# Transformer block with adaptive norms, mixed attention heads, gated FFN, final norm

A Trainium2 kernel in Tile, and a series of changes to it. Each change is traced through the code, then its result is given.

The kernel runs one block on 512 tokens of width 2048, as projections, attention, output projection, gated FFN and final norm, and builds its large products from three matmuls over high and low float32r parts. A `Stream` named `ms` holds one ordered item list: weight items are loaded and split ahead of use, while items with a `use` function, such as the `ada_w` pieces that accumulate on VectorE, run where they stand in the list. `main_items` places one piece at a time beside the weights of the eleven `PROJ` groups (`RATIOS` has one entry per group), of `OUT_GROUPS` and of the FFN; at `j == 3` of a chunk a pending `finish` for the chunk before is called. Attention is cut into generator steps that `Pump` interleaves with the projection matmuls. Semaphores between engines and DMAs follow from the order in which the code accesses each tile, and slots of one tag are given out in the order of first writes.

## The inputs

The reference program's inputs, by name, type and shape:

~~~text
x: float32 [1, 512, 2048]
c: float32 [1, 2048]
ada_w: float32 [1, 2048, 12288]
ada_b: float32 [1, 12288]
norm_mix_g: float32 [1, 2048]
norm_ffn_g: float32 [1, 2048]
w_in: float32 [1, 2048, 5919]
fox_f_bias: float32 [1, 7]
nsa_cmp_w1: float32 [1, 2, 2048, 64]
nsa_cmp_w2: float32 [1, 2, 64, 64]
nsa_cmp_pos: float32 [1, 2, 32, 64]
diff_lambda: float32 [1, 4, 64]
diff_subln_g: float32 [1, 128]
w_out: float32 [1, 2048, 2048]
ffn_w_gate: float32 [1, 2048, 5632]
ffn_w_up: float32 [1, 2048, 5632]
ffn_w_down: float32 [1, 5632, 2048]
final_norm_g: float32 [2048]
~~~

## The kernel

This version passes the check below. Parts that the changes do not touch are left out, as marked.

~~~python
import math
from collections import deque
from contextlib import ExitStack
import numpy as np
import concourse.bass as bass
import concourse.tile as tile
from concourse import mybir
from concourse._compat import with_exitstack
from concourse.masks import make_identity
F32 = mybir.dt.float32
F32R = mybir.dt.float32r
AF = mybir.ActivationFunctionType
OP = mybir.AluOpType
AX = mybir.AxisListType
S, D, DFF, NIN = 512, 2048, 5632, 5919
KT = D // 128
TB = S // 128
HD = 64
EPS = 1e-6
NEG = -1e30
FOX_Q, FOX_K, FOX_V, FOX_F = 0, 448, 896, 1344
NSA_Q, CMP_K, GATE = 1351, 1863, 2631
DIL_Q, DIL_K, DIL_V = 2655, 3231, 3807
DIFF_Q, DIFF_K, DIFF_V = 4383, 4895, 5407
NSA_SLOPE = [float(np.float32(2.0 ** (-8.0 * h / 8))) for h in range(1, 9)]
DIL_SLOPE = [float(np.float32(2.0 ** (-8.0 * h / 9))) for h in range(1, 10)]
DIFF_SLOPE = [float(np.float32(2.0 ** (-8.0 * h / 4))) for h in range(1, 5)]
LAM_INIT = 0.8 - 0.6 * math.exp(-0.0)
class Stream:
    def __init__(self, nc, pool, raw_bufs, split_bufs):
        self.nc, self.pool = nc, pool
        self.items, self.loaded, self.his, self.los, self.pos = [], 0, 0, 0, 0
        self.rb, self.sb, self.high, self.low = raw_bufs, split_bufs, deque(), deque()
    def add(self, nk, ncol, parts, views=None, patch=None, use=None, keep=False):
        self.items.append(dict(nk=nk, ncol=ncol, parts=parts, views=views, patch=patch, use=use, keep=keep))
    def load(self, n):
        nc = self.nc
        while self.loaded < min(n, len(self.items)):
            it = self.items[self.loaded]
            raw = self.pool.tile([128, 512], F32, name="wraw", tag="wraw", bufs=self.rb)
            for r0, src in it.get("rows", ()):
                nc.sync.dma_start(raw[r0:r0 + 64], src)
            dst = raw[:, 0:it["nk"] * it["ncol"]].rearrange("p (k c) -> p k c", k=it["nk"])
            for c0, w, src in it["parts"]:
                nc.sync.dma_start(dst[:, :, c0:c0 + w], src)
            it["raw"] = raw
            self.loaded += 1
    def split_hi(self, n):
        nc = self.nc
        while self.his < min(n, len(self.items)):
            it = self.items[self.his]
            self.load(self.his + 1)
            if it["use"]:
                it["high"], it["low"] = it["use"](it["raw"]) or (None, None)
                if it["high"]:
                    self.high.append(it["high"])
            else:
                it["hi"] = self.pool.tile([128, 512], F32R, name="whi", tag="whi", bufs=self.sb)
                w = it["nk"] * it["ncol"]
                for of, to in it["views"] or [(lambda t: t[:, 0:w],) * 2]:
                    nc.scalar.copy(to(it["hi"]), of(it["raw"]))
                if it["patch"]:
# ... lines 63 to 66 left out
    def split_lo(self, n):
        nc = self.nc
        self.split_hi(n)
        while self.los < min(n, len(self.items)):
# ... lines 71 to 77 left out
            else:
                while self.low:
                    self.low.popleft()()
                it["lo"] = self.pool.tile([128, 512], F32R, name="wlo", tag="wlo", bufs=self.sb)
                w = it["nk"] * it["ncol"]
                for of, to in it["views"] or [(lambda t: t[:, 0:w],) * 2]:
                    nc.vector.tensor_tensor(to(it["lo"]), of(raw), to(it["hi"]).bitcast(F32), OP.subtract)
                if it["patch"]:
# ... lines 86 to 88 left out
    def get(self):
        while True:
            it = self.items[self.pos]
            self.split_lo(self.pos + 1)
            self.pos += 1
            if not it["use"]:
                return it.pop("hi"), it.pop("lo"), it["nk"], it["ncol"]
    def ahead(self):
        n, p, q = 0, self.pos, self.pos
        while p < len(self.items) and n < self.sb - 2:
            if not self.items[p]["use"]:
                n, q = n + 1, p
            p += 1
        self.split_lo(q)
        self.split_hi(p)
class Pump:
    def __init__(self, width, held, base):
        self.width, self.held, self.base = width, held, base
        self.waiting, self.active, self.chain = deque(), [], deque(maxlen=6)
        self.now, self.credit, self.n, self.ended, self.turned = 0.0, 0.0, 0, {0}, 0.0
    def add(self, prep, steps, after=0, chained=False, wait=0.0, early=0):
        self.n += 1
        u = dict(prep=prep, steps=steps, n=self.n, after=after, chained=chained, wait=wait, done=0, due=0.0)
        self.waiting.insert(max(0, len(self.waiting) - early), u)
        return self.n
    def prepare(self, n):
        for u in list(self.waiting)[0:n]:
            if u["prep"]:
                u["prep"]()
                u["prep"], u["due"] = None, self.now + u["wait"]
    def may(self, u, due):
        if due and u["due"] > self.now:
            return False
        if u["chained"]:
            c = list(self.chain)
            if u in c:
                c = c[0:c.index(u)]
            if c and (c[-1]["done"] <= u["done"] or due and u["done"] == 0 and c[-1]["done"] == 1 and c[-1]["due"] > self.now):
                return False
            for start, end, n in self.held:
                if u["done"] == start and sum(1 for v in c if start < v["done"] <= end) >= n:
                    return False
        return True
    def more(self):
        return any(u["chained"] for u in self.waiting)
    def step(self, due=False):
        self.prepare(3)
        for u in self.active:
            if self.may(u, due):
                break
        else:
            for u in self.waiting:
                if u["chained"] or u["after"] in self.ended:
                    break
            else:
                u = None
            if not u or len(self.active) >= self.width or u["after"] not in self.ended or not self.may(u, due):
                return bool(self.active) and not due and self.force()
            self.waiting.remove(u)
            self.active.append(u)
            if u["chained"]:
                self.chain.append(u)
        self.go(u)
        return True
    def force(self):
        raise RuntimeError("attention's steps wait for each other")
    def go(self, u):
        try:
            cost, wait = next(u["steps"])
        except StopIteration as e:
            cost, wait = e.value
            self.active.remove(u)
            self.ended.add(u["n"])
        u["done"] += 1
        if u["n"] in self.ended:
            u["done"] = 99
        self.now += cost
        u["due"] = self.now + wait
        self.credit -= cost + self.base
    def run(self, us, ratio, most=1.5):
        self.now += us
        self.credit = min(self.credit + us * ratio, most)
        while self.credit > 0 and self.step(True):
            pass
    def until(self, n):
        while n not in self.ended and self.step():
            pass
    def drain(self):
        while self.step():
            pass
BASE = 0.5
EARLY = 2
GAP = 1.0
WAIT, DWAIT = 2, 3
CMPW = (4.0, 4.0)
TURN = 1.5
RATIOS = [1.4] * 11
TAIL_RATIO = 1.1
DIRECT = 10
FOX_DIL = [("f0", "f1"), ("f2", "f3"), ("f4", "f5"), ("f6", "d2"), ("d0", "d1"), ("d3", "d4"), ("d6", "d7"), ("d5", "d8")]
def _cols(which, head):
    base = {"qf": FOX_Q, "kf": FOX_K, "vf": FOX_V, "qd": DIL_Q, "kd": DIL_K, "vd": DIL_V}[which + head[0]]
    return (HD, base + HD * int(head[1]))
PROJ = [([("k", 0), ("k", 1), ("k", 2)], [(384, FOX_K)]), ([("v", 0), ("v", 1), ("v", 2)], [(384, FOX_V)])]
# ... lines 193 to 195 left out
EARLY_K = 14
OUT_GROUPS = [(0, 3, 0, EARLY_K), (3, 2, 0, EARLY_K), (0, 3, EARLY_K, KT), (3, 2, EARLY_K, KT), (5, 3, 0, KT), (8, 4, 0, KT),
              (12, 4, 0, KT)]
FFN_CHUNKS = [range(4 * i, min(4 * i + 4, DFF // 256)) for i in range(6)]
FFN_ORDER = []
# ... lines 201 to 206 left out
def block_kernel(ctx: ExitStack, tc: tile.TileContext, a, out):
# ... lines 208 to 211 left out
    const = ctx.enter_context(tc.tile_pool(name="const", bufs=1))
    dram = ctx.enter_context(tc.tile_pool(name="dram", bufs=1, space=bass.MemoryType.DRAM))
    psum = ctx.enter_context(tc.tile_pool(name="psum", bufs=1, space=bass.MemoryType.PSUM))
    main = ctx.enter_context(tc.tile_pool(name="main", bufs=1))
    ms = Stream(nc, main, 7, 6)
    before_ffn = ctx.enter_context(ExitStack())
    qk_pool = before_ffn.enter_context(tc.tile_pool(name="qk", bufs=1))
    def bank(tag, bufs=1):
        return psum.tile([128, 512], F32, name="ps_" + tag, tag=tag, bufs=bufs)
    def acc_bank():
        return bank("acc", 3)
    def mm(o, l, r, start, stop):
        nc.tensor.matmul(o, l, r, start=start, stop=stop)
    def mm3(o, lh, ll, rh, rl, first, last):
        mm(o, lh, rh, first, False)
        mm(o, lh, rl, False, False)
        mm(o, ll, rh, False, last)
    def rows(src, r0, nk, c0, ncol, ld):
        return bass.AP(tensor=src.tensor, offset=src.offset + r0 * ld + c0,
                       ap=[[ld, 128], [128 * ld, nk], [1, ncol]])
    ident = const.tile([128, 128], F32, name="ident")
    make_identity(nc, ident)
    ones = const.tile([128, 128], F32, name="ones")
    nc.vector.memset(ones, 1.0)
    esel = const.tile([128, 2], F32, name="esel")
# ... lines 237 to 240 left out
    start_pool = early.enter_context(tc.tile_pool(name="start", bufs=1))
    def uv_tile(pool):
        return pool.tile([128, S], F32, name="uv", tag="uv", bufs=2)
# ... lines 244 to 247 left out
    QK_BUFS = 14
    def qk_tile(dt=F32):
        return qk_pool.tile([128, S], dt, name="qk", tag="qk", bufs=QK_BUFS)
    ADA_BUFS = 6
    def ada_tile():
        return start_pool.tile([128, 4, 256], F32, name="adar", tag="adar", bufs=ADA_BUFS)
# ... lines 254 to 263 left out
    wf = const.tile([128, KT, 7], F32, name="wf")
    nc.gpsimd.dma_start(wf, rows(w_in, 0, KT, FOX_F, 7, NIN))
    fb = const.tile([128, 7], F32, name="fb")
    nc.gpsimd.dma_start(fb, a["fox_f_bias"][0:1, :].to_broadcast([128, 7]))
    nc.scalar.dma_start(lv, a["diff_lambda"])
    gsub = const.tile([128, 1], F32, name="gsub")
    nc.gpsimd.dma_start(gsub, a["diff_subln_g"].rearrange("l p -> p l"))
    def iota(t, pattern, base, cm):
        nc.gpsimd.iota(t, pattern=pattern, base=base, channel_multiplier=cm,
                       allow_small_or_imprecise_dtypes=True)
    def keep(t, pattern, base, cm, fill):
        nc.gpsimd.affine_select(t, t, pattern=pattern, compare_op=OP.is_ge, fill=fill, base=base,
                                channel_multiplier=cm)
    tri = const.tile([128, 128], F32, name="tri")
    nc.gpsimd.memset(tri, 0.0)
    keep(tri, [[-1, 128]], 0, 1, NEG)
    triu = const.tile([128, 128], F32, name="triu")
    nc.gpsimd.memset(triu, 1.0)
    keep(triu, [[1, 128]], 0, -1, 0.0)
    Tc = const.tile([128, TB, 32], F32, name="Tc")
    iota(Tc, [[-1024, TB], [128, 32]], 248, -8)
    keep(Tc, [[128, TB], [-16, 32]], -31, 1, NEG)
    rv = const.tile([128, TB], F32, name="rv")
    nc.gpsimd.memset(rv, 1.0)
    keep(rv[:, 0:1], [[0, 1]], -31, 1, 0.0)
    ccol = const.tile([128, 16], F32, name="ccol")
    vcol = const.tile([128, 128], F32, name="vcol")
    b1p = const.tile([128, 2, 16], F32, name="b1p")
    A1 = const.tile([128, 16], F32, name="A1")
    H1 = const.tile([128, 16], F32, name="H1")
    G1 = const.tile([128, 16], F32, name="G1")
    A2 = const.tile([128, 16], F32, name="A2")
    H2 = const.tile([128, 16], F32, name="H2")
    ls = const.tile([1, 4], F32, name="ls")
# ... lines 298 to 309 left out
    def columns_turned():
        pb = bank("pt", 2)
        nc.tensor.transpose(pb[:, 0:16], ce, ident[0:16, 0:16])
        nc.vector.tensor_copy(ccol, pb[:, 0:16])
        pb = bank("pt", 2)
        nc.tensor.transpose(pb[:, 0:128], vecs, ident)
        mm(pb[:, 128:130], ones[0:1, :], ls[:, 2:4], True, True)
        nc.vector.tensor_copy(vcol, pb[:, 0:128])
        nc.vector.tensor_copy(nlam, pb[:, 128:129])
    nlam = const.tile([128, 1], F32, name="nlam")
    ada_r = []
    def ada_load():
        n = len(ada_r)
        if n < 64:
            kp, sec, jq = n // 8, 1 - n % 2, (n % 8) // 2
            t = ada_tile()
            nc.sync.dma_start(t, rows(ada_w, 512 * jq, 4, sec * D + 256 * kp, 256, 6 * D))
            ada_r.append(t)
    for _ in range(ADA_BUFS - 1):
        ada_load()
    xT = start_pool.tile([128, KT, S], F32, name="xT")
    xTd = [dram.tile([128, S], F32, name=f"xTd{k}") for k in range(KT)]
    ssq = const.tile([128, TB, 4], F32, name="ssq")
    rs1 = const.tile([128, TB], F32, name="rs1")
# ... lines 334 to 353 left out
    def rstd_of(ss, n):
        nc.vector.tensor_scalar(ss, ss, 1.0 / n, EPS, op0=OP.mult, op1=OP.add)
        nc.scalar.activation(ss, ss, AF.Sqrt)
        nc.vector.reciprocal(ss, ss)
    rb = start_pool.tile([128, S], F32, name="rb")
    uh = [None] * KT
    ul = [None] * KT
    def u_tiles(k):
        uh[k] = main.tile([128, S], F32R, name="uh", tag="uh", bufs=KT)
        ul[k] = main.tile([128, S], F32R, name="ul", tag="ul", bufs=KT)
    def u_hi(pool, k, src, rb, A, H):
        u_tiles(k)
        v = uv_tile(pool)
        nc.vector.scalar_tensor_tensor(v, src, A[:, k:k + 1], rb, op0=OP.mult, op1=OP.mult)
        nc.scalar.activation(uh[k], v, AF.Identity, bias=H[:, k:k + 1])
        return lambda: nc.vector.scalar_tensor_tensor(ul[k], v, H[:, k:k + 1], uh[k].bitcast(F32), op0=OP.add,
                                                      op1=OP.subtract)
    def ada_do(kp):
        pb = bank("pv")
        pb2 = bank("sc", 2) if kp == 0 else None
        ac = start_pool.tile([128, 256], F32, name="ac", tag="ac", bufs=1)
# ... lines 375 to 391 left out
        R = start_pool.tile([128, 256], F32, name="R", tag="R", bufs=1)
# ... lines 393 to 406 left out
    mixd = [dram.tile([128, S], F32, name=f"mixd{i}") for i in range(16)]
    cumd = dram.tile([8, S], F32, name="cumd")
    wdd = dram.tile([9, S], F32, name="wdd")
    G2 = {}
    mh, ml = [None] * 16, [None] * 16
    def ada_chunks():
        late = []
        def piece(sec, q, j, box):
            def use(raw):
                if j == 0:
                    box["acc"] = const.tile([128, 512], F32, name="aacc", tag="aacc", bufs=2)
                    nc.vector.tensor_scalar(box["acc"], raw, ccol[:, 0:1], None, op0=OP.mult)
                else:
                    nc.vector.scalar_tensor_tensor(box["acc"], raw, ccol[:, j:j + 1], box["acc"], op0=OP.mult, op1=OP.add)
                if j == 3 and late:
                    late.pop()()
                if j == 15:
                    late.append(lambda: finish(sec, q, box["acc"]))
            return use
# ... lines 426 to 442 left out
        for sec in (2, 3, 4, 5):
            for q in range(4):
                box = {}
                for j in range(16):
                    yield lambda sec=sec, q=q, j=j, box=box: ms.add(
                        1, 512, [(0, 512, rows(ada_w, 128 * j, 1, sec * D + 512 * q, 512, 6 * D))],
                        use=piece(sec, q, j, box))
        yield lambda: ms.add(1, 512, [], use=lambda raw: late.pop()())
    spare = [lambda: bank("pt", 2)]
    ada_more = ada_chunks()
    def add_ada(n):
        for _ in range(n):
            f = next(ada_more, None)
            if f:
                f()
    def mix_use(k):
        def use(raw):
            mh[k] = main.tile([128, S], F32R, name="uh", tag="uh", bufs=KT)
            ml[k] = main.tile([128, S], F32R, name="ul", tag="ul", bufs=KT)
# ... lines 462 to 464 left out
            def high():
                nc.scalar.copy(mh[k], raw)
            def low():
                nc.vector.tensor_tensor(ml[k], raw, mh[k].bitcast(F32), OP.subtract)
            if 7 <= k < 12:
                return high, low
# ... lines 471 to 474 left out
    def mix_items(k):
        if 7 <= k < 12:
            r = (2 * k - 15, 2 * k - 14)
            ms.add(1, 512, [], use=mix_w.append, keep=True)
            ms.items[-1]["rows"] = [(64 * i, wdd[h:h + 1, :].to_broadcast([64, S])) for i, h in enumerate(r) if h >= 0]
        ms.add(1, 512, [(0, 512, mixd[k][:, None, :])], use=mix_use(k), keep=7 <= k < 12)
    def main_items():
        n = 0
        for names, cols in PROJ:
            for k in range(KT):
                c0, ps = 0, []
                for w, c in cols:
                    ps.append((c0, w, rows(w_in, 128 * k, 1, c, w, NIN)))
                    c0 += w
                ms.add(1, 384, ps)
                add_ada(k % 8 < 6)
                while names is PROJ[-1][0] and n < k - 5:
                    mix_items(n)
                    n += 1
        for d0, nd, ka, kb in OUT_GROUPS:
            for k in range(ka, kb):
                ms.add(1, 128 * nd, [(0, 128 * nd, rows(a["w_out"], 128 * k, 1, 128 * d0, 128 * nd, D))])
                while n < min(12, k + 11):
                    mix_items(n)
                    n += 1
                add_ada(d0 != 5 or k > 6)
        for chunk in FFN_ORDER:
            if chunk[0] == "gu":
                for k in range(KT):
                    ms.add(1, 512, [(0, 256, rows(a["ffn_w_gate"], 128 * k, 1, 256 * chunk[1], 256, DFF)),
                                    (256, 256, rows(a["ffn_w_up"], 128 * k, 1, 256 * chunk[1], 256, DFF))])
                    add_ada(chunk[1] > 0)
            else:
                for dc in range(4):
                    for f in chunk[1]:
                        ms.add(1, 512, [(0, 512, rows(a["ffn_w_down"], 128 * f, 1, 512 * dc, 512, D))])
    def f_patch(k):
        def patch(hi, lo):
            if lo is None:
                nc.scalar.copy(hi[:, 280:287], wf[:, k, :])
                return
            nc.vector.tensor_tensor(lo[:, 280:287], wf[:, k, :], hi[:, 280:287].bitcast(F32), OP.subtract)
        return patch
    def start_banks():
        return [acc_bank() for _ in range(3)] + [bank("sc", 2), bank("sc", 2), bank("pt", 2), bank("pt", 2)]
    by_group = [(lambda t: t.rearrange("p (s t c) -> p t s c", s=2, t=4),
                 lambda t: t.rearrange("p (t s c) -> p t s c", s=2, t=4))]
    order = [(1, k) for k in range(8)] + [(2, k) for k in range(8)] + [(1, k) for k in range(8, 16)] + \
            [(2, k) for k in range(8, 16)]
# ... lines 524 to 532 left out
    RING_ORDER = {1: (6, 3, 5, 0, 1, 2, 4), 2: (0, 1, 4, 2, 5, 3, 6)}
# ... lines 534 to 541 left out
    def ada_step():
        while plan and plan[0][0] <= slot[0]:
            next(plan.popleft()[1])
        slot[0] += 1
# ... lines 546 to 551 left out
    dg = uv_tile(start_pool).rearrange("p (t c) -> p t c", t=TB)
    nc.vector.tensor_tensor(dg, ident[:, None, :].to_broadcast([128, TB, 128]),
                            rs1[:, :, None].to_broadcast([128, TB, 128]), OP.mult)
    mm(pb, ones, dg.rearrange("p t c -> p (t c)"), True, True)
    nc.scalar.copy(rb, pb)
# ... lines 557 to 592 left out
    att = att_stack.enter_context(tc.tile_pool(name="att", bufs=1))
    cmp_k, cmp_v, slc_k, slc_vT, win_k, win_vT, gfT = part[1]
    nsa_q, fox_q = part[2][0:4], part[2][4:7]
    T8 = att.tile([128, 512], F32, name="T8")
    iota(T8, [[8, 512]], -8 * 384, -8)
    keep(T8, [[-1, 512]], 384, 1, NEG)
    T0 = att.tile([128, 256], F32, name="T0")
# ... lines 600 to 602 left out
    T1 = att.tile([128, 128], F32, name="T1")
    iota(T1, [[32, 128]], 0, -32)
    keep(T1, [[-1, 128]], 0, 1, NEG)
    T2 = att.tile([128, 128], F32, name="T2")
# ... lines 607 to 610 left out
    def att_tile(tag, bufs, shape=(128, 512)):
        return att.tile(list(shape), F32, name="at_" + tag, tag=tag, bufs=bufs)
    def v_tile():
        return att_tile("v", 5)
    def b_tile():
        return att_tile("b", 4)
    def stage_tile():
        return att_tile("stage", 2)
# ... lines 619 to 672 left out
    def cost_of(n):
        return 0.43 * max(n, 256) / 512 if n > 128 else 0.22
    def plain_score(q, k, s, cols, keys):
        r = slice(64 * s, 64 * s + 64)
        return lambda o: mm(o, q()[r, cols], k()[r, keys], True, True)
    def split_score(d, kk, lo, s, cols, keys):
        def go(o):
            mm(o, d()[s][:, cols], kk()[s][:, keys], True, False)
            mm(o, lo()[s][:, cols], kk()[s][:, keys], False, True)
        return go
    def split_keys(k, kk):
        for s in range(2):
            r, t = slice(64 * s, 64 * s + 64), slice(64 - 64 * s, 128 - 64 * s)
            kk.append(qk_tile(F32R))
            nc.scalar.copy(kk[s][r], k[r])
            nc.vector.tensor_tensor(kk[s][t], k[r], kk[s][r].bitcast(F32), OP.subtract)
            yield 0, GAP
    def twice_queries(q, d):
        for s in range(2):
            d.append(qk_tile(F32R))
            for t in range(2):
                nc.scalar.copy(d[s][64 * t:64 * t + 64], q[64 * s:64 * s + 64])
            yield 0, GAP
    low = [[att.tile([128, S], F32R, name=f"lo{i}{s}") for s in range(2)] for i in range(2)]
# ... lines 697 to 699 left out
    def low_queries(q, d):
        lo = low.pop(0)
        low.append(lo)
        for s in range(2):
            r = slice(64 * s, 64 * s + 64)
            nc.vector.tensor_tensor(lo[s][r], q[r], d[s][r].bitcast(F32), OP.subtract)
        return lo
# ... lines 707 to 720 left out
    def prep_once(f):
        done = []
        def g():
            if not done:
                done.append(1)
                f()
        return g
    G = att_tile("G", 1, (128, TB, 24))
# ... lines 729 to 772 left out
    def turn(src, dst):
        while pump.now < pump.turned:
            yield 0, pump.turned - pump.now
        pb = bank("pt", 2)
        for j in range(TB):
            nc.tensor.transpose(pb[:, 128 * j:128 * j + 128], src[:, 128 * j:128 * j + 128], ident)
        nc.vector.tensor_copy(dst, pb)
        pump.turned = pump.now + TURN
        yield from ()
        return 0.44, 0
# ... lines 783 to 900 left out
    def split_nsa_keys():
        for b, k in enumerate((slc_k, win_k)):
            kks[b] = []
            yield from split_keys(k, kks[b])
        ds[0] = []
        yield from twice_queries(nsa_q[0], ds[0])
        return 0, 0
    pump.add(None, split_nsa_keys(), compressed)
    cmp_end = pump.add(None, cmp_attention(), compressed)
    def split_nsa_queries(t):
        while t == 0 and len(ds.get(t, ())) < 2:
            yield 0, GAP
        if t not in ds:
            ds[t] = []
            yield from twice_queries(nsa_q[t], ds[t])
        los[t] = low_queries(nsa_q[t], ds[t])
        yield 0, 1.5
        return 0, 0
    def alibi(slopes, T):
        tiles = []
        def prep():
            for sl in slopes:
                t = b_tile()
                n = T.shape[-1]
                nc.gpsimd.tensor_scalar(t[:, 0:n], T, sl, None, op0=OP.mult)
                tiles.append(t)
        return tiles, prep_once(prep)
# ... lines 928 to 939 left out
                def extra(o, t=t, cols=cols):
                    for s in range(2):
                        mm(o[64 * s:64 * s + 64, cols], vc4[32 * t:32 * t + 32, s, :], pTc[32 * t:32 * t + 32, s, cols],
                           False, True)
# ... lines 944 to 950 left out
    pd = {(w, p): dram.tile([128, S], F32, name=f"pd_{w}{p}") for w in "qkv" for p in range(8 + DIRECT - 7)}
    PERM = (None, 4, 16)
    def order_of(p, half):
        if p >= 8 or FOX_DIL[p][half][0] == "f":
            return 0
        return int(FOX_DIL[p][half][1]) // 3
    def permuted(eng, dst, src, g):
        if g == 0:
            eng(dst, src)
        else:
            eng(dst.rearrange("p (r m) -> p r m", r=PERM[g]), src.rearrange("p (m r) -> p r m", r=PERM[g]))
    def keep_tile(key, pb):
        t = att_tile("kt", 3)
        g = [order_of(key[1], s) for s in range(2)]
        if g[0] == g[1]:
            permuted(nc.scalar.copy, t, pb, g[0])
        else:
            for s in range(2):
                r = slice(64 * s, 64 * s + 64)
                permuted(nc.scalar.copy, t[r], pb[r], g[s])
        nc.gpsimd.dma_start(pd[key], t)
    dmx = att_tile("dmx", 1, (128, 9, TB))
    dzz = att_tile("dzz", 1, (128, 9, TB))
    def fetch(p, box):
        def prep():
            for w in "vkq":
                box[w] = qk_tile()
                nc.gpsimd.dma_start(box[w], pd[w, p])
        return prep_once(prep)
    def turn_box(box, split, first=None, wait=5.0, last=WAIT):
        if first:
            first()
            yield 0, wait
        box["vn"] = v_tile()
        yield from turn(box["v"], box["vn"])
# ... lines 986 to 993 left out
    def score_of(box, split, s, cols, keys):
        if split:
            return split_score(lambda: box["d"], lambda: box["kk"], lambda: box["lo"], s, cols, keys)
        return plain_score(lambda: box["q"], lambda: box["k"], s, cols, keys)
    def add_pair(p):
        box, pv = {}, {}
        split = p < 5
        turned = pump.add(fetch(p, box) if p else None, turn_box(box, split, None if p else fetch(p, box)), wait=5.0,
                          early=EARLY if p else 0)
        heads = [(h[0], int(h[1])) for h in FOX_DIL[p]]
        C = [None, None]
        for i in range(TB):
            cols = slice(128 * i, 128 * i + 128)
            subs, bs, save = [], [None, None], []
            def prep(i=i, bs=bs):
                for s, (kind, h) in enumerate(heads):
                    if kind == "f":
                        if C[s] is None:
                            C[s] = att_tile("c", 2)
                            nc.sync.dma_start(C[s], cumd[h:h + 1, :].to_broadcast([128, S]))
                        n = 128 * (i + 1)
                        t = b_tile()
                        nc.gpsimd.tensor_scalar(t[:, 0:n], C[s][:, 0:n], cq8[:, i, h:h + 1], None, op0=OP.add)
                        nc.gpsimd.tensor_tensor(t[:, n - 128:n], t[:, n - 128:n], tri, OP.add)
                        bs[s] = t
                    else:
                        if C[s] is None:
                            T = (T0, T1, T2)[h // 3]
                            C[s] = b_tile()
                            nc.gpsimd.tensor_scalar(C[s][:, 0:T.shape[-1]], T, DIL_SLOPE[h], None, op0=OP.mult)
                        bs[s] = C[s]
            for s, (kind, h) in enumerate(heads):
                if kind == "f":
                    k0, c0 = 0, 0
                elif h < 3:
# ... lines 1029 to 1032 left out
                n = 128 * (i + 1 - k0)
                subs.append(dict(score=score_of(box, split, s, cols, slice(128 * k0, 128 * (i + 1))), n=n, half=s,
                                 cost=cost_of(n),
                                 bias=lambda s=s, bs=bs, c0=c0, n=n: bs[s][:, c0:c0 + n],
                                 v=lambda j, s=s, k0=k0: box["vn"][:, 128 * (k0 + j) + 64 * s:128 * (k0 + j) + 64 * s + 64]))
                if kind == "d":
                    save.append((s, h, i))
            fin = None
            if i == TB - 1:
                fin = lambda o: store_heads(o, [(s, h if k == "f" else 15 + h, order_of(p, s))
                                                for s, (k, h) in enumerate(heads)])
            pump.add(prep_once(prep), unit(subs, pv, cols, fin=fin, save=save), turned, True, 2.0)
        return pump.n
    def dil_weights():
        def turned(src, g):
            pb = bank("pt", 2)
            for b in range(TB):
                nc.tensor.transpose(pb[0:3, 128 * b:128 * b + 128], src[:, 3 * g:3 * g + 3, b], ident)
            if g == 0:
                return pb[0:3], lambda t: t[0:3]
            r = (None, 4, 16)[g]
            return pb[0:3].rearrange("p (r m) -> p r m", r=r), lambda t: t[0:3].rearrange("p (m r) -> p r m", r=r)
        rm = []
        for g in range(3):
# ... lines 1057 to 1075 left out
        for g in range(3):
            nc.vector.tensor_tensor(rm[g][0:3], rm[g][0:3], top[0:3], OP.mult)
            nc.gpsimd.dma_start(wdd[3 * g:3 * g + 3, :], rm[g][0:3])
        return 0, 0
    projected, mraw = [], {}
    def diff_units(h, box):
# ... lines 1082 to 1085 left out
        else:
            turned = pump.add(fetch(8 + h, box), turn_box(box, True, last=DWAIT), wait=7.0, early=EARLY)
        def one(i):
            n = 128 * (i + 1)
# ... lines 1090 to 1150 left out
        return pump.add(None, norm(), last)
    def weights_still(bk, rh, rl, ntile, done, ratio, want=None, ks=(0, KT)):
        for k in range(*ks):
            if want:
                want(k)
            hi, lo, _, _ = ms.get()
            for n in range(ntile):
                b = slice(128 * n, 128 * n + 128)
                mm3(bk[n], hi[:, b], lo[:, b], rh[k], rl[k], k == 0, k == KT - 1)
                if n == 0:
                    ms.ahead()
                if k == KT - 1:
                    done(n, bk[n])
                pump.run(0.65, ratio, 3.0 if k == KT - 1 else 1.5)
    def data_still(bk, lh, ll, ks, done, by_tile):
        def one(t, n, hi, lo):
            b = slice(128 * t, 128 * t + 128)
            mm3(bk[t], lh[ks[n]][:, b], ll[ks[n]][:, b], hi, lo, n == 0, n == len(ks) - 1)
            if t == 0 and not by_tile:
                ms.ahead()
            if n == len(ks) - 1:
                done(t, bk[t])
# ... lines 1173 to 1182 left out
    for p in range(3):
        nc.sync.dma_start(pd["q", p], fox_q[p])
    diff_end = [0] * 4
    def attend(g):
        if g == 1:
            for p in range(3):
                add_pair(p)
        elif 2 <= g < 7:
            add_pair(g + 1)
            if g == 6:
                dilw.append(pump.add(None, dil_weights(), pump.n))
        elif 7 <= g < DIRECT:
            diff_end[g - 7] = diff_units(g - 7, {})
    def keep_diff(box, w, pb):
        box[w] = att_tile("kt", 3)
        nc.scalar.copy(box[w], pb)
    dilw = []
    for g, (keys, _) in enumerate(PROJ):
        box = {}
        weights_still([acc_bank() for _ in range(3)], uh, ul, 3,
                      lambda n, pb: keep_diff(box, keys[n][0], pb) if g >= DIRECT else keep_tile(keys[n], pb), RATIOS[g],
                      want=lambda k: attend(g - 1) if k == 5 else None)
        if g >= DIRECT:
            diff_end[g - 7] = diff_units(g - 7, box)
# ... lines 1207 to 1209 left out
    def mix_late(step):
        for i in range(4):
            if i not in mraw and (i < 2 or mraw.get(i - 2) == 0):
                if step >= (8 + i if i < 2 else 2 * EARLY_K):
                    pump.until(diff_end[i])
                if diff_end[i] and diff_end[i] in pump.ended:
                    t = att_tile("c", 2)
                    nc.gpsimd.dma_start(t, mixd[12 + i])
                    mraw[i] = (t, step)
            if mraw.get(i) and step >= min(mraw[i][1] + 3, 2 * EARLY_K):
                mix_use(12 + i)(mraw[i][0])[1]()
                mraw[i] = 0
    held = [acc_bank() for _ in range(3)]
    weights_still(held, mh, ml, 3, None, TAIL_RATIO, want=mix_late, ks=(0, EARLY_K))
    while pump.more():
        pump.step()
    held += [bank("sc", 2), bank("sc", 2)]
    weights_still(held[3:5], mh, ml, 2, None, TAIL_RATIO, want=lambda k: mix_late(EARLY_K + k), ks=(0, EARLY_K))
    while mraw.get(3) != 0:
        mix_late(2 * EARLY_K)
    pump.drain()
    before_ffn.close()
    ffn = ctx.enter_context(tc.tile_pool(name="ffn", bufs=1))
    nat = ffn.tile([128, TB, D], F32, name="nat")
    g2b = ffn.tile([128, D], F32, name="g2b")
    G2["g2"] = g2b
    ht_stack = ExitStack()
    htp = ht_stack.enter_context(tc.tile_pool(name="ht", bufs=1))
    rb2 = htp.tile([128, S], F32, name="rb2")
    sacc = htp.tile([128, S], F32, name="sacc")
    hT = [htp.tile([128, S], F32, name=f"hT{d}") for d in range(KT)]
    for d in range(KT):
        nc.gpsimd.dma_start(hT[d], xTd[d])
    nc.gpsimd.dma_start(g2b, ada_b[0:1, 5 * D:6 * D].to_broadcast([128, D]))
    turn_no = [0]
    def next_four():
        turn_no[0] += 1
        if turn_no[0] % 2:
            spare[0] = acc_bank
            return [bank("sc", 2), bank("sc", 2), bank("pt", 2), bank("pt", 2)]
        spare[0] = lambda: bank("sc", 2)
        return [acc_bank(), acc_bank(), acc_bank(), bank("pv")]
    def out_done(d0):
        def done(n, pb):
            d = d0 + n
            nc.vector.scalar_tensor_tensor(hT[d], pb, G1[:, d:d + 1], hT[d], op0=OP.mult, op1=OP.add)
            if sqs:
                sq = sqs.pop()
                nc.vector.tensor_tensor(sacc, sacc, sq, OP.add)
            if d == 0:
                nc.scalar.activation(sacc, hT[d], AF.Square)
                return
            sqs.append(ffn.tile([128, S], F32, name="tmp", tag="tmp", bufs=4))
            nc.scalar.activation(sqs[0], hT[d], AF.Square)
            if d == KT - 1:
                nc.scalar.activation(rb2[:, 0:1], ones[:, 0:1], AF.Sqrt)
        return done
    sqs = []
    def natural(t, g):
        pb = spare[0]()
        for j in range(4):
            nc.tensor.transpose(pb[:, 128 * j:128 * j + 128], hT[4 * g + j][:, 128 * t:128 * t + 128], ident)
        nc.scalar.copy(nat[:, t, 512 * g:512 * g + 512], pb)
        yield from ()
        return 0.44, 0
    def first_out(k):
        if k == 4:
            for n in range(5):
                out_done(0)(n, held[n])
    for bk, part in ((held[0:3], OUT_GROUPS[2]), (held[3:5], OUT_GROUPS[3])):
        weights_still(bk, mh, ml, len(bk), lambda n, pb: None, 0, ks=part[2:4])
    turned = 0
    for d0, nd, _, _ in OUT_GROUPS[4:]:
        if d0 == 5:
            spare[0] = lambda: bank("sc", 2)
            bk = [bank("pt", 2), bank("pt", 2), bank("pv")]
        else:
            bk = next_four()
        weights_still(bk, mh, ml, nd, out_done(d0), 0.4, want=first_out if d0 == 5 else None)
        pump.drain()
        while 4 * turned + 4 <= d0 + nd < KT:
            for t in range(TB):
                pump.add(None, natural(t, turned))
            turned += 1
    turn_no[0] = 0
    rs2 = htp.tile([128, TB], F32, name="rs2")
    dg2 = uv_tile(htp).rearrange("p (t c) -> p t c", t=TB)
    pb = bank("pt", 2)
    for t in range(TB):
        b = slice(128 * t, 128 * t + 128)
        mm(pb[:, 2 * t:2 * t + 2], sacc[:, b], ones[:, 0:2], True, False)
        mm(pb[:, 2 * t:2 * t + 2], sqs[0][:, b], ones[:, 0:2], False, True)
    nc.vector.tensor_copy(rs2, pb[:, 0:2 * TB:2])
    rstd_of(rs2, D)
    nc.vector.tensor_tensor(dg2, ident[:, None, :].to_broadcast([128, TB, 128]),
                            rs2[:, :, None].to_broadcast([128, TB, 128]), OP.mult)
    spare[0] = acc_bank
    for t in range(TB):
        pump.add(None, natural(t, turned))
    pump.step()
    pump.step()
    pbr = bank("pt", 2)
    mm(pbr, ones, dg2.rearrange("p t c -> p (t c)"), True, True)
    second = {0: u_hi(htp, 0, hT[0], pbr, A2, H2)}
    nc.scalar.copy(rb2, pbr)
    second[0]()
    second[1] = u_hi(htp, 1, hT[1], rb2, A2, H2)
    pump.drain()
    def u_next(k):
        if k + 2 < KT:
            second[k + 2] = u_hi(htp, k + 2, hT[k + 2], rb2, A2, H2)
        if k + 1 < KT:
            second[k + 1]()
    hid = {}
    hid_pool = [None]
    def gu_done(p, bk):
        def done(n, pb):
            if n < 2:
                return
            i = n - 2
            s = ffn.tile([128, S], F32, name="tmp", tag="tmp", bufs=4)
            nc.scalar.activation(s, bk[i], AF.Silu)
            nc.vector.tensor_tensor(s, s, pb, OP.mult)
            h = hid_pool[0].tile([128, S], F32R, name="hh", tag="hh", bufs=10)
            l = hid_pool[0].tile([128, S], F32R, name="hl", tag="hl", bufs=10)
            nc.scalar.copy(h, s)
            nc.vector.tensor_tensor(l, s, h.bitcast(F32), OP.subtract)
            hid[2 * p + i] = (h, l)
        return done
    gfb = []
    fss = ffn.tile([128, TB, 4], F32, name="fss")
    frs = ffn.tile([128, TB], F32, name="frs")
    def final_root(t):
        r = frs[:, t:t + 1]
        nc.vector.tensor_reduce(r, fss[:, t, :], axis=AX.X, op=OP.add)
        nc.vector.tensor_scalar(r, r, 1.0 / D, EPS, op0=OP.mult, op1=OP.add)
        nc.scalar.activation(r, r, AF.Sqrt)
    def final_out(t):
        r = frs[:, t:t + 1]
        nc.vector.reciprocal(r, r)
        for q in (1, 0):
            c2 = slice(1024 * q, 1024 * q + 1024)
            if q:
                nc.vector.tensor_scalar(nat[:, t, c2], nat[:, t, c2], r, None, op0=OP.mult)
            else:
                nc.scalar.activation(nat[:, t, c2], nat[:, t, c2], AF.Copy, scale=r)
            (nc.sync if q or t < TB - 1 else nc.scalar).dma_start(out[0, 128 * t:128 * t + 128, c2], nat[:, t, c2])
    def down_done(dc, last):
        def done(t, pb):
            cs = slice(512 * dc, 512 * dc + 512)
            if last and dc == 3 and t:
                final_root(t - 1)
            s = ffn.tile([128, S], F32, name="tmp", tag="tmp", bufs=4)
            nc.vector.tensor_tensor(s, pb, g2b[:, cs], OP.mult)
            nc.vector.tensor_tensor(nat[:, t, cs], nat[:, t, cs], s, OP.add)
            if last:
                j = ffn.tile([128, S], F32, name="tmp", tag="tmp", bufs=4)
                nc.scalar.activation(j, nat[:, t, cs], AF.Square, accum_out=fss[:, t, dc:dc + 1])
                nc.gpsimd.tensor_tensor(nat[:, t, cs], nat[:, t, cs], gfb[dc], OP.mult)
                if dc == 3:
                    if t:
                        final_out(t - 1)
                    if t == TB - 1:
                        final_root(t)
                        final_out(t)
        return done
    for step in FFN_ORDER:
        if step[0] == "gu":
            bk = next_four()
            done = gu_done(step[1], bk)
            if hid_pool[0] is None:
                kept = []
                weights_still(bk, uh, ul, 4, lambda n, pb: kept.append((n, pb)), 0, want=u_next)
                ht_stack.close()
                hid_pool[0] = ctx.enter_context(tc.tile_pool(name="hid", bufs=1))
                for n, pb in kept:
                    done(n, pb)
            else:
                weights_still(bk, uh, ul, 4, done, 0)
        else:
            hh = {f: hid[f][0] for f in step[1]}
            hl = {f: hid[f][1] for f in step[1]}
            if step[2]:
                for dc in range(4):
                    gfb.append(main.tile([128, S], F32, name="gfb", tag="uh", bufs=KT))
# ... lines 1395 to 1399 left out
_INS = ['x', 'c', 'ada_w', 'ada_b', 'norm_mix_g', 'norm_ffn_g', 'w_in', 'fox_f_bias', 'nsa_cmp_w1', 'nsa_cmp_w2',
        'nsa_cmp_pos', 'diff_lambda', 'diff_subln_g', 'w_out', 'ffn_w_gate', 'ffn_w_up', 'ffn_w_down', 'final_norm_g']
def kernel(**inputs):
# ... lines 1403 to 1406 left out
    for name in _INS:
        v = np.ascontiguousarray(inputs[name])
        arrays[f"in_{name}_dram"] = v
        aps[name] = nc.dram_tensor(f"in_{name}_dram", v.shape, mybir.dt.from_np(v.dtype), kind="ExternalInput").ap()
    out = nc.dram_tensor("out_0_dram", (1, S, D), F32, kind="ExternalOutput").ap()
# ... lines 1412 to 1416 left out
~~~

## The check

Each version is built for the chip and then run in the instruction-level simulator with its race detector on. The run must end, and the outputs must be finite and agree with the reference within bounds. A version can fail by a data race (a PSUM bank conflict among them), a semaphore race, a deadlock, NaN or inf, wrong values, a read of memory that it has not written, or a refusal by the build. The simulator fills memory that was never written with NaN and refuses most reads of bytes that still belong to an earlier tile. Tile gives a tile its slot at its first write; tiles of one tag take their slots in the order in which the code first writes them, while other ready work may be reordered; a deadlock over slots is found when the kernel is built.

## Change 1, to the kernel above

~~~diff
--- before.py
+++ after.py
@@ -1238,9 +1238,10 @@
     rb2 = htp.tile([128, S], F32, name="rb2")
     sacc = htp.tile([128, S], F32, name="sacc")
     hT = [htp.tile([128, S], F32, name=f"hT{d}") for d in range(KT)]
-    for d in range(KT):
-        nc.gpsimd.dma_start(hT[d], xTd[d])
-    nc.gpsimd.dma_start(g2b, ada_b[0:1, 5 * D:6 * D].to_broadcast([128, D]))
+    def load_hT(ds):
+        for d in ds:
+            nc.gpsimd.dma_start(hT[d], xTd[d])
+    load_hT(range(5))
     turn_no = [0]
     def next_four():
         turn_no[0] += 1
~~~

The loads of `hT` from `xTd` move into a helper, `load_hT`, which is called once with `range(5)`, and the DMA that fills `g2b` from `ada_b` is taken out. Two things are to be checked: whether every `hT[d]` that `out_done` reads has been written by then, and whether `g2b` holds its slice of `ada_b` before anything reads it.

`load_hT` is called once, and `range(5)` fills `hT[0]` to `hT[4]`, where the removed loop filled all `KT` = 16. At `k == 4` of the group with `d0 == 5`, `first_out` calls `out_done(0)(n, held[n])` for `n` = 0 to 4, and those reads are covered.

At `k == KT - 1` of that group, `weights_still` calls `done(n, bk[n])` with `n` = 0, so `d` is 5, and `nc.vector.scalar_tensor_tensor(hT[d], pb, G1[:, d:d + 1], hT[d], op0=OP.mult, op1=OP.add)` takes `hT[5]` as an input. That tile has had no load. `htp` is opened after `before_ffn.close()`, so its bytes are still those of an earlier tile, and the read is refused. On a chip the residual would be garbage.

`g2b` has lost its load as well. `finish` for `sec` 5 first runs at piece 211, counted from 0. `main_items` lists 132 pieces beside `PROJ` and 73 beside `OUT_GROUPS`, 205 in all, so that access falls in the FFN loop, and `hT[5]` is met first.

Verdict: it reads memory that it has not written, or goes out of bounds.

Result: the version read memory that it had not written, or went out of bounds.

~~~text
RuntimeError: Attempt to read data for sbuf tensor hT5_10061 (id: 1902) accessed memory that's potentially conflicting with
  - at_kt_9294 (line 612, id: 1721)
  - at_kt_9299 (line 612, id: 1722)
~~~

## Change 2, to the kernel above

~~~diff
--- before.py
+++ after.py
@@ -487,7 +487,7 @@
                     ps.append((c0, w, rows(w_in, 128 * k, 1, c, w, NIN)))
                     c0 += w
                 ms.add(1, 384, ps)
-                add_ada(k % 8 < 6)
+                add_ada(names is not PROJ[-1][0] and k % 8 < 7)
                 while names is PROJ[-1][0] and n < k - 5:
                     mix_items(n)
                     n += 1
@@ -1010,7 +1010,7 @@
                     if kind == "f":
                         if C[s] is None:
                             C[s] = att_tile("c", 2)
-                            nc.sync.dma_start(C[s], cumd[h:h + 1, :].to_broadcast([128, S]))
+                            nc.scalar.dma_start(C[s], cumd[h:h + 1, :].to_broadcast([128, S]))
                         n = 128 * (i + 1)
                         t = b_tile()
                         nc.gpsimd.tensor_scalar(t[:, 0:n], C[s][:, 0:n], cq8[:, i, h:h + 1], None, op0=OP.add)
@@ -1238,9 +1238,10 @@
     rb2 = htp.tile([128, S], F32, name="rb2")
     sacc = htp.tile([128, S], F32, name="sacc")
     hT = [htp.tile([128, S], F32, name=f"hT{d}") for d in range(KT)]
-    for d in range(KT):
-        nc.gpsimd.dma_start(hT[d], xTd[d])
-    nc.gpsimd.dma_start(g2b, ada_b[0:1, 5 * D:6 * D].to_broadcast([128, D]))
+    def load_hT(ds):
+        for d in ds:
+            nc.gpsimd.dma_start(hT[d], xTd[d])
+    load_hT(range(5))
     turn_no = [0]
     def next_four():
         turn_no[0] += 1
@@ -1272,8 +1273,10 @@
         nc.scalar.copy(nat[:, t, 512 * g:512 * g + 512], pb)
         yield from ()
         return 0.44, 0
-    def first_out(k):
-        if k == 4:
+    def before_out(d0, nd, k):
+        if k == 2:
+            load_hT(range(d0, d0 + nd))
+        if k == 4 and d0 == 5:
             for n in range(5):
                 out_done(0)(n, held[n])
     for bk, part in ((held[0:3], OUT_GROUPS[2]), (held[3:5], OUT_GROUPS[3])):
@@ -1285,7 +1288,7 @@
             bk = [bank("pt", 2), bank("pt", 2), bank("pv")]
         else:
             bk = next_four()
-        weights_still(bk, mh, ml, nd, out_done(d0), 0.4, want=first_out if d0 == 5 else None)
+        weights_still(bk, mh, ml, nd, out_done(d0), 0.4, want=lambda k: before_out(d0, nd, k))
         pump.drain()
         while 4 * turned + 4 <= d0 + nd < KT:
             for t in range(TB):
@@ -1320,6 +1323,7 @@
             second[k + 2] = u_hi(htp, k + 2, hT[k + 2], rb2, A2, H2)
         if k + 1 < KT:
             second[k + 1]()
+    nc.gpsimd.dma_start(g2b, ada_b[0:1, 5 * D:6 * D].to_broadcast([128, D]))
     hid = {}
     hid_pool = [None]
     def gu_done(p, bk):
~~~

The change re-paces `add_ada` over `PROJ`, issues the `cumd` broadcasts from the scalar queue, splits the `hT` loads between an early `load_hT` call and `before_out`, and places the `g2b` load after `u_next`. Two things are to be checked: whether `load_hT` fills each `hT[d]` before `out_done` reads it, and whether the `g2b` load precedes every access that `finish` makes through `G2["g2"]`.

`load_hT(range(5))` fills `hT[0]` to `hT[4]`, which `out_done(0)` reads at `k == 4` of the group with `d0 == 5`. `weights_still` calls `want(k)` at the top of each trip, so `before_out` loads tiles 5 to 7, 8 to 11 and 12 to 15 at `k == 2` of their groups, and `done` reads them at `k` = 15. All 16 are written first.

The pieces of sections 2 to 4 number 192, so `sec` 5, `q` 1, `j` 3 is piece 211, and its `late.pop()()` runs `finish` for `sec` 5, `q` 0. `PROJ` now lists 10 · 14 = 140 pieces, and `OUT_GROUPS` lists 14 + 14 + 2 + 2 + 9 + 16 = 57 before its last group, which holds 197 to 212.

Piece 211 therefore stands between the weights of `k` = 14 and `k` = 15 there, and `get()` passes it inside the loop over `OUT_GROUPS[4:]`. The `g2b` load comes after that loop, behind `u_next`. `finish` adds onto a `g2b` that nothing has filled, in reused bytes, and the later load would also erase its columns.

Verdict: it reads memory that it has not written, or goes out of bounds.

Result: the version read memory that it had not written, or went out of bounds.

~~~text
RuntimeError: Attempt to read data for sbuf tensor g2b_10081 (id: 1902) accessed memory that's potentially conflicting with
  - lo00_2162 (line 696, id: 407)
~~~

## Change 3, to the kernel above

~~~diff
--- before.py
+++ after.py
@@ -487,7 +487,7 @@
                     ps.append((c0, w, rows(w_in, 128 * k, 1, c, w, NIN)))
                     c0 += w
                 ms.add(1, 384, ps)
-                add_ada(k % 8 < 6)
+                add_ada(names is not PROJ[-1][0] and k % 8 < 7)
                 while names is PROJ[-1][0] and n < k - 5:
                     mix_items(n)
                     n += 1
@@ -1238,9 +1238,10 @@
     rb2 = htp.tile([128, S], F32, name="rb2")
     sacc = htp.tile([128, S], F32, name="sacc")
     hT = [htp.tile([128, S], F32, name=f"hT{d}") for d in range(KT)]
-    for d in range(KT):
-        nc.gpsimd.dma_start(hT[d], xTd[d])
-    nc.gpsimd.dma_start(g2b, ada_b[0:1, 5 * D:6 * D].to_broadcast([128, D]))
+    def load_hT(ds):
+        for d in ds:
+            nc.gpsimd.dma_start(hT[d], xTd[d])
+    load_hT(range(5))
     turn_no = [0]
     def next_four():
         turn_no[0] += 1
@@ -1272,8 +1273,12 @@
         nc.scalar.copy(nat[:, t, 512 * g:512 * g + 512], pb)
         yield from ()
         return 0.44, 0
-    def first_out(k):
-        if k == 4:
+    def before_out(d0, nd, k):
+        if k == 2:
+            load_hT(range(d0, d0 + nd))
+            if d0 == 8:
+                nc.gpsimd.dma_start(g2b, ada_b[0:1, 5 * D:6 * D].to_broadcast([128, D]))
+        if k == 4 and d0 == 5:
             for n in range(5):
                 out_done(0)(n, held[n])
     for bk, part in ((held[0:3], OUT_GROUPS[2]), (held[3:5], OUT_GROUPS[3])):
@@ -1285,7 +1290,7 @@
             bk = [bank("pt", 2), bank("pt", 2), bank("pv")]
         else:
             bk = next_four()
-        weights_still(bk, mh, ml, nd, out_done(d0), 0.4, want=first_out if d0 == 5 else None)
+        weights_still(bk, mh, ml, nd, out_done(d0), 0.4, want=lambda k: before_out(d0, nd, k))
         pump.drain()
         while 4 * turned + 4 <= d0 + nd < KT:
             for t in range(TB):
~~~

The change re-paces `add_ada` over `PROJ`, loads the first five `hT` tiles early and the others from `before_out`, and issues the `g2b` load there when `d0 == 8`. Two things are to be checked: whether the `g2b` load precedes every access that `finish` makes through `G2["g2"]`, and whether `load_hT` fills each `hT[d]` before `out_done` reads it.

`finish` for `sec` 5 first runs at piece 211, which is `q` 1, `j` 3 after 192 + 16 earlier pieces. The first ten `PROJ` groups list 14 pieces each and the last lists none, 140 in all; the out groups before `d0 == 8` add 14 + 14 + 2 + 2 + 9 = 41. The group with `d0 == 8` thus holds pieces 181 to 196, and the last group 197 to 212.

The load is issued at `k == 2` of `d0 == 8`. `ahead` stops after `self.sb - 2` = 4 weight items, so the stream has then run no piece beyond 185. `finish` follows the load in the code, and the tracked dependency makes it wait for the data. The new pacing is never behind the old one, which had listed 132 pieces by the end of `PROJ`, so `G1`, `H2` and `A2` are finished no later.

`load_hT(range(5))` covers the reads of `out_done(0)` at `k == 4`. At `k == 2`, `before_out` loads 3, 4 and 4 tiles using the current `d0` and `nd`, and `done` reads them at `k` = 15. All 16 tiles are written before use.

Verdict: it passes the check.

Result: the version passed the check.

## Change 4, on top of change 3

~~~diff
--- before.py
+++ after.py
@@ -1010,7 +1010,7 @@
                     if kind == "f":
                         if C[s] is None:
                             C[s] = att_tile("c", 2)
-                            nc.sync.dma_start(C[s], cumd[h:h + 1, :].to_broadcast([128, S]))
+                            nc.scalar.dma_start(C[s], cumd[h:h + 1, :].to_broadcast([128, S]))
                         n = 128 * (i + 1)
                         t = b_tile()
                         nc.gpsimd.tensor_scalar(t[:, 0:n], C[s][:, 0:n], cq8[:, i, h:h + 1], None, op0=OP.add)
@@ -1325,6 +1325,7 @@
             second[k + 2] = u_hi(htp, k + 2, hT[k + 2], rb2, A2, H2)
         if k + 1 < KT:
             second[k + 1]()
+    nc.gpsimd.dma_start(g2b, ada_b[0:1, 5 * D:6 * D].to_broadcast([128, D]))
     hid = {}
     hid_pool = [None]
     def gu_done(p, bk):
~~~

The `cumd` broadcasts into `C[s]` move from the sync queue to the scalar queue, and a load of `g2b` from `ada_b` is added after `u_next`, beside the one in `before_out`. Two things are to be checked: whether each `C[s]` load can get its slot without blocking work its release needs, and whether `g2b` holds the finished gate when `down_done` reads it.

Tag `c` has two slots, and `add_pair` first writes `C[s]` in a pair's first `prep`. `prepare` works from the front of `waiting`, so the order of these writes is the same on either queue. The readers that release a slot are the `nc.gpsimd.tensor_scalar` calls of earlier preps, which are not on the scalar queue and stand before the load in the code. The move likely holds back none of the work that frees the slot.

In the version it starts from, `before_out` loads `g2b` at `d0 == 8`. Piece 211 then runs `finish` for `sec` 5, `q` 0, whose sums cover columns 0 to 511. `PROJ` lists 140 pieces and `OUT_GROUPS` 73, so piece 211 lies in the last out group, before its `k` = 15 weights.

The added `nc.gpsimd.dma_start(g2b, ...)` stands after that loop and writes all `D` columns. Being later in the code, it is ordered after `finish` and puts the bare `ada_b` slice back. `finish` for `q` 1 runs at piece 227, so columns from 512 are completed afterwards, but columns 0 to 511 are not. `down_done` with `dc` = 0 multiplies by an unfinished gate, and the outputs are finite but wrong.

Verdict: it gives wrong values.

Result: the version gave wrong values.

~~~text
output 0 (1, 512, 2048): relative error 4.829e-01 (under 2e-2 is asked for); farthest at (0, 397, 165): -4.671900749206543 for 67.96692657470703
~~~
